# A change to a kernel

A Trainium2 kernel in raw Bass. Each change is traced through the code before it is run; then its result is given, and at the end why.

## The inputs

From the reference program:

~~~python
D_MODEL = 2048
BATCH = 1
SEQ = 256
DEPTH = 1
CHUNK = 64
Q_BLOCK = 128
SB_HEADS = 8
SB_HEAD_DIM = 128
D_SB = SB_HEADS * SB_HEAD_DIM
D_CONV = D_MODEL // 2
CONV_WIDTH = 31
D_FF = 4 * D_MODEL
EPS = 1e-6
IN_SPLITS = (D_SB, D_SB, D_SB, D_CONV, D_CONV, D_MODEL, D_MODEL)
D_IN = sum(IN_SPLITS)
MEM_LEN = 256
RMS_EPS = 1e-6
DN_HEAD_DIM = 128
DN_WIDTH = D_MODEL // 2
DN_HEADS = DN_WIDTH // DN_HEAD_DIM
DN_CONV = 4
DN_CHUNK = 64
RW_HEAD_DIM = 64
RW_WIDTH = D_MODEL - DN_WIDTH
RW_HEADS = RW_WIDTH // RW_HEAD_DIM
RW_DECAY_LORA = 64
RW_AAA_LORA = 64
RW_GATE_LORA = 128
RW_GN_EPS = 64e-5
DN_COLS = 4 * DN_WIDTH + 2 * DN_HEADS
RW_COLS = 3 * RW_WIDTH + RW_DECAY_LORA + RW_AAA_LORA + RW_GATE_LORA
IN_COLS = DN_COLS + RW_COLS
XA_HEADS = 4
XA_HEAD_DIM = 128
XA_WIDTH = XA_HEADS * XA_HEAD_DIM
FFN_HIDDEN = 4 * D_MODEL
_drawn_inputs = setup_inputs
def setup_inputs(seed=0):
    out = dict(first_inputs(seed))
    for name, value in second_inputs(seed + 1).items():
        if name != "x":
            out[name + "_2"] = value
    return out
def setup_inputs(seed=0):
    import zlib
    import numpy as np
    out = dict(_drawn_inputs(seed))
    spreads = {}
    factors = {'g_conv_ln': 3.865,
     'b_conv_ln': 4.654,
     'g_post_mix': 3.362,
     'g_pre_mlp': 3.772,
     'g_post_mlp': 4.06,
     'mix_norm_w_2': 4.854,
     'dn_norm_w_2': 64.0,
     'rw_w2_2': 64.0,
     'rw_a0_2': 5.393,
     'rw_a2_2': 5.964,
     'rw_k_k_2': 64.0,
     'rw_k_a_2': 8.0,
     'rw_ln_w_2': 175.908,
     'rw_ln_b_2': 200.0,
     'xa_norm_w_2': 42.911,
     'mem_norm_w_2': 43.053,
     'ffn_norm_w_2': 35.328,
     'final_norm_w_2': 21.082}
    for name, (base, spread) in spreads.items():
        noise = np.random.default_rng([zlib.crc32(name.encode()), seed]).standard_normal(out[name].shape)
        drawn = base * np.exp(spread * noise) if base else spread * noise
        out[name] = jnp.asarray(drawn.astype(out[name].dtype))
    for name, factor in factors.items():
        out[name] = (out[name] * factor).astype(out[name].dtype)
    return out
~~~

## The kernel

This version passes the check below. Parts that the changes do not touch are left out, as marked.

~~~python
from contextlib import ExitStack
import numpy as np
import concourse.bass as bass
from concourse import mybir
F32 = mybir.dt.float32
F32R = mybir.dt.float32r
ALU = mybir.AluOpType
ACT = mybir.ActivationFunctionType
AX = mybir.AxisListType
P = 128
T = 256
D = 2048
DT = D // P
EPS = 1e-6
PAD = 4
COLS = T + PAD
BW = 256
KG = 4
RING = 4
# ... lines 20 to 39 left out
LEVELS = 7
HALF = P // 2
# ... lines 42 to 47 left out
    before = (i[:, None] < i[None, :]).astype(np.float32)
# ... lines 49 to 65 left out
        self.k0, self.x_from, self.bias, self.tiles, self.norm = k0, x_from, bias, tiles, norm
# ... lines 67 to 69 left out
        self.groups = k // (P * self.kg)
        self.blocks = n // self.bw
        self.b0, self.s0, self.sum0, self.sq0 = plan.blocks, plan.slabs, plan.sums, plan.squares
# ... lines 73 to 87 left out
        self.sem, self.names, self.n = sem, names, 0
    def at(self, name, r=0):
        return r * len(self.names) + self.names.index(name) + 1
    def done(self, ins, name, r=0):
        self.n += 1
        assert self.at(name, r) == self.n, (name, r, self.names[(self.n - 1) % len(self.names)])
        ins.then_inc(self.sem, 1)
    def wait(self, eng, name, r=0):
        eng.wait_ge(self.sem, self.at(name, r))
class Plan:
    def __init__(self):
        self.blocks = self.slabs = self.sums = self.squares = self.halves = 0
        self.stages = []
def build_program(nc, a, out):
    plan = Plan()
    ctx = ExitStack()
    with ctx:
# ... lines 105 to 112 left out
        def sem(name):
            return ctx.enter_context(nc.semaphore(name))
        raw = at("raw", [P, RING, KG, BW], F32)
        hi = at("hi", [P, RING, KG, BW], F32R)
        lo = at("lo", [P, RING, KG, BW], F32R)
# ... lines 118 to 125 left out
        xb = at("xb", [P, DT, 2 * T], F32R)
        work_at = top[0]
        work = at("work", [P, 64, COLS], F32)
# ... lines 129 to 136 left out
        def const(name):
            return cst[:, CONSTS.index(name), :]
        def v1(name, i=0):
            return vec[:, V1[name] + i:V1[name] + i + 1]
        pg = ctx.enter_context(nc.psum_tensor("pg", [P, 2, 2, 2 * T], F32))
        p4 = ctx.enter_context(nc.psum_tensor("p4", [P, 4, 512], F32))
        ps = [p4[:, n] for n in range(4)]
        w_in = a["w_in"]
        TA, TB, TQ, TK, TV, TGS, TGC, TY = 0, 8, 16, 24, 32, 0, 40, 56
# ... lines 146 to 162 left out
        raw_in = [sem(f"raw_in{n}") for n in range(RING)]
        hi_ready = sem("hi_ready")
        lo_ready = sem("lo_ready")
        slab_used = sem("slab_used")
        half_out = sem("half_out")
        evacuated = sem("evacuated")
# ... lines 169 to 177 left out
        glu_sig, glu_u = sem("glu_sig"), sem("glu_u")
        att_z, att_zs, att_ln, att_sp, att_s, att_t = [sem("att_" + n) for n in ("z", "zs", "ln", "sp", "s", "t")]
        att_a, att_vt, att_o, att_hi, att_lo, att_vp = [sem("att_" + n) for n in ("a", "vt", "o", "hi", "lo", "vp")]
# ... lines 181 to 187 stand in the diff
        acc_turned, acc_added, acc_tile, acc_first = [sem("acc_" + n) for n in ("turned", "added", "tile", "first")]
        mem_sq, mem_sum, mem_rs, mem_hi, kv_out, kv_in = [sem(n) for n in ("mem_sq", "mem_sum", "mem_rs", "mem_hi",
                                                                           "kv_out", "kv_in")]
        MEM, MEM_SQ, MEM_SUM, MEM_RS, ADD_TMP = 32, 48, 50, 51, 52
        seq = {"dve": 0, "act": 0}
        def dve_link(ins):
            seq["dve"] += 1
            ins.then_inc(dve_seq, 1)
            nc.vector.wait_ge(dve_seq, seq["dve"])
# ... lines 197 to 200 left out
        def run_blocks(eng, n, unroll, body, after=None, each=None):
# ... lines 202 to 217 left out
        def load_weights(sp, g, part=0):
            w = g.w.rearrange("(k p) n -> p k n", p=P)
            def one(v, j):
                slot, turn, s = g.slab(v // g.unroll, v % g.unroll, j)
                k = g.k0 // P + j * KG
                sp.wait_ge(lo_ready, s + 1)
                sp.dma_start(raw[:, slot], w[:, k:k + KG, g.n0 + v * BW:g.n0 + (v + 1) * BW]).then_inc(raw_in[slot], 16)
# ... lines 225 to 231 left out
            def block(i, v):
                first = sp.snap(g.n0 + (i * g.unroll + v) * g.bw) if not isinstance(i, int) else g.n0 + (i * g.unroll + v) * g.bw
                for j in range(g.groups):
                    slot, turn, s = g.slab(i, v, j)
                    k = g.k0 // P + j * g.kg
                    sp.wait_ge(lo_ready, s + 1)
                    sp.dma_start(wide(raw[:, slot]) if g.tokens else raw[:, slot],
                                 w[:, k:k + g.kg, bass.ds(first, g.bw)]).then_inc(raw_in[slot], 16)
            run_blocks(sp, g.blocks, g.unroll, block)
        def split_hi_one(act, g, j):
            slot, turn, s = g.slab(0, 0, j)
            act.wait_ge(raw_in[slot], turn * 16 + 16)
            act.wait_ge(slab_used, s + 1)
            nc.scalar.activation(hi[:, slot], raw[:, slot], ACT.Copy).then_inc(hi_ready, 1)
        def split_lo_one(dve, g, j):
            slot, turn, s = g.slab(0, 0, j)
            dve.wait_ge(hi_ready, s + 1)
            nc.vector.tensor_tensor(lo[:, slot], raw[:, slot], hi[:, slot].bitcast(F32), ALU.subtract).then_inc(lo_ready, 1)
        def split_hi(act, g, i, v, each=None, left=0):
            for j in range(g.groups - left):
                slot, turn, s = g.slab(i, v, j)
                act.wait_ge(raw_in[slot], turn * 16 + 16)
                act.wait_ge(slab_used, s + 1)
                nc.scalar.activation(hi[:, slot, :, 0:g.tiles * P], raw[:, slot, :, 0:g.tiles * P], ACT.Copy).then_inc(hi_ready, 1)
                if each:
                    each()
        def take_half(act, g, i, v):
# ... lines 259 to 261 left out
            par = (g.b0 + v) % 2
            act.wait_ge(slab_used, g.slab(i, v, g.groups - 1)[2] + 1 + RING)
# ... lines 264 to 272 left out
        def gemm_act(act, g, after=None, follows=None, each=None, left=0, after_first=False):
# ... lines 274 to 285 left out
        def split_lo(dve, g, i, v, each=None, left=0):
            for j in range(g.groups - left):
                slot, turn, s = g.slab(i, v, j)
                dve.wait_ge(hi_ready, s + 1)
                wide_ = slice(0, g.tiles * P)
                nc.vector.tensor_tensor(lo[:, slot, :, wide_], raw[:, slot, :, wide_], hi[:, slot, :, wide_].bitcast(F32),
                                        ALU.subtract).then_inc(lo_ready, 1)
                if each:
                    each()
        def evacuate(dve, g, i, v):
            t = i * g.unroll + v
            par = (g.b0 + v) % 2
            into, tile, off = g.dst
            if g.tokens:
                dve.wait_ge(slab_used, g.slab(i, v, g.groups - 1)[2] + 1 + RING)
# ... lines 301 to 342 left out
            nc.vector.scalar_tensor_tensor(out=sq[:, :, :], in0=sq[:, :, :], scalar=0.0,
                                           in1=rs[:, None, :].to_broadcast([P, 2, T]), op0=ALU.max,
                                           op1=ALU.mult).then_inc(scaled, 1)
            dve.wait_ge(scaled, own_sq)
            nc.vector.tensor_tensor(sq[:, :, :], sq[:, :, :], sq[:, :, :], ALU.mult).then_inc(squared, 1)
            dve.wait_ge(squared, own_sq)
            nc.vector.tensor_copy(place, sq[:, :, :]).then_inc(rounded, 1)
# ... lines 350 to 362 stand in the diff
                after(n)
        def tokens_slab(pe, g, par, j, slot, s):
            first, last = j == 0, j == g.groups - 1
# ... lines 366 to 371 left out
            pe.wait_ge(lo_ready, s + 1 + RING)
# ... lines 373 to 376 left out
            ins.then_inc(slab_used, 1)
        def gemm_pe(pe, g, after=None, x_tiles=None, of=None, each=None, begun=0):
            def block(i, v, waits=False):
                par = (g.b0 + v) % 2
                k0 = begun if begun and not i and not v else 0
                pe.wait_ge(evacuated, g.b0 + i * g.unroll + v + 1)
                for j in range(g.groups):
                    slot, turn, s = g.slab(i, v, j)
# ... lines 385 to 387 left out
                    elif waits:
                        pe.wait_ge(x_ready, x_tiles + KG * (j + 1))
                    if g.tokens:
                        tokens_slab(pe, g, par, j, slot, s)
# ... lines 392 to 400 stand in the diff
                    pe.wait_ge(lo_ready, s + 1 + RING)
                    for t in range(g.tiles):
                        c = t * P
                        for k in range(k0, KG):
                            kk = g.x_from + j * KG + k
                            ins = nc.tensor.matmul(pg[:, par, t, 0:T], lhsT=lo[:, slot, k, c:c + P],
                                                   rhs=g.x[:, kk, 0:T], start=False,
                                                   stop=(j == g.groups - 1 and k == KG - 1))
                    ins.then_inc(slab_used, 1)
# ... lines 410 to 421 left out
        def first_act(act, j):
            act.wait_ge(resid_in[j], 16)
            for k in range(4 * j, 4 * j + 4):
                nc.scalar.activation(xb[:, k, 0:T], resid[:, k], ACT.Copy, scale=v1("g_pre_mix", k)).then_inc(first_hi, 1)
# ... lines 426 to 428 left out
        def first_dve(dve, j):
            for k in range(4 * j, 4 * j + 4):
                dve.wait_ge(first_hi, k + 1)
                nc.vector.scalar_tensor_tensor(out=xb[:, k, T:2 * T], in0=resid[:, k], scalar=v1("g_pre_mix", k),
                                               in1=xb[:, k, 0:T].bitcast(F32), op0=ALU.mult,
                                               op1=ALU.subtract).then_inc(x_ready, 1)
# ... lines 435 to 439 left out
        def norm_act(act, n, src, off, tile0, ready, k0=0):
# ... lines 441 to 490 left out
        def norm_pool(pool, n, each=None):
# ... lines 492 to 507 left out
        xm = small[:, 120:136]
# ... lines 509 to 518 left out
        def token_beside_act(act, g):
            def after(m):
# ... lines 521 to 546 left out
                ins = nc.vector.tensor_scalar(token_diag[:, t], const("ident"), token_inv[:, t:t + 1], None, ALU.mult)
# ... lines 548 to 599 left out
        def gained_beside_act(act, g, n, m, gain):
            def after(b):
# ... lines 602 to 626 left out
        def gained_beside_dve(dve, m, gain):
            def after(b):
# ... lines 629 to 633 left out
        def norm_pe(pe, n, k0=0, k1=DT):
# ... lines 635 to 662 left out
        def y_beside_act(act, g, e, n, weight):
            def after(m):
# ... lines 665 to 749 left out
        both = lambda name: const(name)[:, None, :].to_broadcast([P, 2, P])
        def att_pe(pe, m):
# ... lines 752 to 762 left out
            if m % 2 == 0:
# ... lines 764 to 772 left out
                nc.tensor.transpose(ps[2][:, 0:P], v[:, 0:P], const("ident"))
                nc.tensor.transpose(ps[2][:, P:T], v[:, P:T], const("ident")).then_inc(att_vp, 1)
# ... lines 775 to 780 left out
        def att_act(act, m):
            h = m // 2
            if m % 2 == 0 and h > 0:
                act.wait_ge(att_o, h)
                nc.scalar.activation(xb[:, h - 1, 0:T], ps[3][:, 0:T], ACT.Copy).then_inc(att_hi, 1)
            if h >= SB_H:
                return
            if m % 2 == 0:
# ... lines 789 to 791 left out
                nc.scalar.activation(vt[:, :, :], ps[2][:, 0:T].rearrange("p (a b) -> p a b", a=2),
                                     ACT.Copy).then_inc(att_vt, 1)
# ... lines 794 to 800 left out
        def att_dve(dve, m):
            h = m // 2
            if m % 2 == 0 and h > 0:
                dve.wait_ge(att_hi, h)
                nc.vector.tensor_tensor(xb[:, h - 1, T:2 * T], ps[3][:, 0:T], xb[:, h - 1, 0:T].bitcast(F32),
                                        ALU.subtract).then_inc(att_lo, 1)
            if h >= SB_H:
                return
            if m % 2 == 0:
# ... lines 810 to 814 left out
                dve_link(nc.vector.scalar_tensor_tensor(out=la[:, :], in0=zs[:, :], scalar=0.0, in1=la[:, :],
                                                        op0=ALU.max, op1=ALU.add))
                nc.vector.tensor_tensor(diag(la), diag(la), both("before"), ALU.mult).then_inc(att_sp, 1)
            else:
                dve.wait_ge(att_s, h + 1)
                dve_link(nc.vector.tensor_tensor(zs[:, :], zs[:, :], ps[1][:, 0:3 * P], ALU.subtract))
# ... lines 821 to 827 stand in the diff
            for c in range(c0, c1):
                ins = nc.tensor.matmul(ps[0][:, 0:T], lhsT=const("ones"), rhs=work[:, TY + c, PAD:COLS],
                                       start=(c == 0), stop=(c == 7))
# ... lines 831 to 839 left out
        def ln_act(act, m):
            if m == 0:
                act.wait_ge(ln_mid, 1)
                nc.scalar.activation(ln_tmp, conv_y, ACT.Square).then_inc(ln_sq, 1)
            if m == 2:
# ... lines 845 to 853 stand in the diff
            if m == 5:
                act.wait_ge(ln_f, 1)
                nc.scalar.activation(xb[:, 8:16, 0:T], conv_y, ACT.Copy).then_inc(ln_hi, 1)
        def ln_mid_dve(dve):
            dve.wait_ge(ln_sum, 1)
            nc.vector.scalar_tensor_tensor(out=conv_y, in0=ps[0][:, None, 0:T].to_broadcast([P, 8, T]),
                                           scalar=-1.0 / CV, in1=conv_y, op0=ALU.mult, op1=ALU.add).then_inc(ln_mid, 1)
        def ln_dve(dve, m):
            if m == 2:
# ... lines 863 to 875 stand in the diff
                                        ALU.subtract).then_inc(x_ready, 16)
        gates = lambda t0: work[:, t0:t0 + DT, PAD:COLS]
        def pair(x, m, a0=0, a1=T):
            return x[:, 2 * m:2 * m + 2, a0:a1]
        def gate_act(act, t0, m, done):
            nc.scalar.activation(pair(gates(t0), m), pair(gates(t0), m), ACT.Sigmoid).then_inc(done, 1)
        def merge_act(act, m):
            if m >= 0:
                act.wait_ge(merged, m + 1)
                nc.scalar.activation(pair(xa, m), pair(gates(TGS), m), ACT.Copy).then_inc(merged_hi, 1)
        def merge_dve(dve, m):
            if m >= 1:
                dve.wait_ge(merged_hi, m)
                nc.vector.tensor_tensor(pair(xa, m - 1, T, 2 * T), pair(gates(TGS), m - 1),
                                        pair(xa, m - 1).bitcast(F32), ALU.subtract).then_inc(x_ready, 2)
            if m < 8:
# ... lines 892 to 897 stand in the diff
            c = NV1 + V2[name] + i
            return vec[:, c:c + 1]
        w2in = a["w_in_2"]
        DQ, DK, DV, DZ, RR, RK, RV, RL, RG, GA, GB = 0, 8, 16, 24, 32, 40, 48, 56, 57, 58, 59
        g_dn = Gemm(plan, "dn", w2in, D, 0, 1024, xa, "normed", (work, DQ, PAD), norm=4)
        g_gab = Gemm(plan, "gab", w2in, D, 4096, BW, xa, "normed", (work, GA, PAD), tiles=1, norm=4)
# ... lines 904 to 907 left out
        g_rv = Gemm(plan, "rw v", w2in, D, 4112 + 2048, 1024, xa, "normed", (work, RV, PAD), norm=4)
        g_oa = Gemm(plan, "w_out dn", a["w_out_2"], D // 2, 0, D, xb, "add", (resid, 0, 0))
        g_ob = Gemm(plan, "w_out rw", a["w_out_2"], D // 2, 0, D, xb, "add", (resid, 0, 0), x_from=8, k0=D // 2)
        g_xq = Gemm(plan, "xa_q", a["xa_wq_2"], D, 0, 512, xa, "normed", (work, 8, PAD), norm=5)
        g_xo = Gemm(plan, "xa_o", a["xa_wo_2"], 512, 0, D, xb, "add", (resid, 0, 0))
# ... lines 913 to 921 left out
        slot = lambda name, n: over(name, [P, 8, P], "xb", 4096 * n)
# ... lines 923 to 951 left out
        rw_nm = [over(f"rw_nm{c}", [P, 8, HALF], "xa", 2048 * c) for c in range(2)]
# ... lines 953 to 955 left out
        rw_xx = over("rw_xx", [P, 2, 2, 4, HALF], "xa", 8192)
        rw_xt = over("rw_xt", [P, 8, P], "xa", 12288)
        rw_mat = {n: over("rw_" + n, [P, 8, P], "xa", 16384 + 4096 * i) for i, n in enumerate(("ba", "ka", "br", "kr"))}
        rw_g2 = over("rw_g2", [P, 1024], "xa", 20480)
        xs = over("xs", [P, 8, T], "work", 16 * COLS * 4)
        xp = over("xp", [P, 8, T], "work", 16 * COLS * 4 + 8192)
        xv = over("xv", [P, 4, 2, P], "work", 16 * COLS * 4 + 16384)
# ... lines 963 to 967 left out
        FOUR = {"a": (0, slice(0, 4)), "b": (1, slice(4, 8))}
        LOW, HIGH = slice(0, HALF), slice(HALF, P)
        half4 = lambda n: ps[n][:, 0:T].rearrange("p (b c) -> p b c", b=4)
        pair4 = lambda n: p4[:, 2 * n:2 * n + 2, T:2 * T].rearrange("p x (b c) -> p x b c", b=4)
        swapped = ((LOW, HIGH), (HIGH, LOW))
        def inverse_pe(pe, S, r, upper, nm, xx, tt):
            last = LEVELS - 1
            for l in range(LEVELS):
                for s_, (n, four) in FOUR.items():
                    if l < last:
                        (S.first if not l else S.pool or S.dve).wait(pe, f"m{l}{s_}", r)
                    if l:
                        S.dve.wait(pe, f"u{l - 1}{s_}", r)
# ... lines 981 to 990 left out
                                ins = nc.tensor.matmul(half4(2 * n)[h, m], lhsT=nm[0][h, 4 * n + m], rhs=const("ident")[h, h],
                                                       start=True, stop=True)
# ... lines 993 to 996 left out
                for s_, (n, four) in FOUR.items():
                    S.act.wait(pe, f"t{l}{s_}", r)
# ... lines 999 to 1011 left out
        def inverse_act(act, S, r, xx, tt, xt):
            yield
            for l in range(1, LEVELS):
                h = slice(0, P) if l + 1 < LEVELS else LOW
                for s_, (n, four) in FOUR.items():
                    S.pe.wait(act, f"t{l}{s_}", r)
                    if l > 1:
                        S.pe.wait(act, f"u{l - 1}{s_}", r)
                    S.act.done(nc.scalar.activation(tt[h, four], half4(2 * n)[h], ACT.Copy), f"t{l}{s_}", r)
                if l + 1 == LEVELS:
                    S.dve.wait(act, f"u{l - 1}b", r)
# ... lines 1023 to 1028 left out
        eye = masks[:, LEVELS - 1, None, :].to_broadcast([P, 4, HALF])
        def inverse_m0_dve(S, r, n_, nm):
            for s_, (n, four) in FOUR.items():
                S.first.done(nc.vector.tensor_tensor(nm[0][:, four], n_[:, four, LOW], mask(0), ALU.mult), f"m0{s_}", r)
        def inverse_x0_dve(dve, S, r, nm, xx):
            S.first.wait(dve, "m0b", r)
            for h, o in swapped:
# ... lines 1036 to 1044 stand in the diff
                        S.dve.done(nc.vector.tensor_tensor(nm[0][:, four], n_[:, four, LOW], mask(l + 1), ALU.mult),
                                   f"m{l + 1}{s_}", r)
                    if not l:
                        S.dve.done(nc.vector.tensor_tensor(xx[:, n, 0], eye, half4(2 * n), ALU.subtract), f"u0{s_}", r)
                yield
                if not l:
                    continue
                for s_, (n, four) in FOUR.items():
                    S.dve.wait(dve, f"u{l - 1}{s_}", r)
                    S.pe.wait(dve, f"u{l}{s_}", r)
                    if l < last:
                        ins = nc.vector.tensor_tensor(xx[:, n], xx[:, n], pair4(n), ALU.subtract)
                    else:
                        ins = nc.vector.tensor_scalar(xt[LOW, four, HIGH], half4(2 * n + 1)[LOW], -1.0, None, ALU.mult)
                    S.dve.done(ins, f"u{l}{s_}", r)
                yield
        class Trio:
            def __init__(self, name, pe, dve, act, pool=None):
                self.pool = Steps(sem(f"{name}_pool"), pool) if pool else None
                self.pe, self.dve, self.act = (Steps(sem(f"{name}_{e}"), x) for e, x in
                                               (("pe", pe), ("dve", dve), ("act", act)))
                self.first = self.dve
        all4 = p4[:, :, :].rearrange("p a (b c) -> p (a b) c", b=2)
        dn_tap, dn_acc, dn_sig, dn_silu = [sem("dn_" + n) for n in ("tap", "acc", "sig", "silu")]
# ... lines 1069 to 1158 left out
            L2.dve.done(nc.vector.tensor_tensor(k, k, l2_rn[:, 1:8:2], ALU.mult), "done", b)
# ... lines 1160 to 1240 left out
                nc.tensor.transpose(q2(0, n), col.to_broadcast([P, P]), const("ident"))
            for n, (hh, c) in enumerate(units):
                col = gt[:, 16 + 8 * c + H + hh:16 + 8 * c + H + hh + 1]
                ins = nc.tensor.transpose(q2(2, n), col.to_broadcast([P, P]), const("ident"))
# ... lines 1245 to 1262 left out
                ins = nc.tensor.transpose(q2(2, n), chunk(DV + H + hh, c), const("ident"))
# ... lines 1264 to 1266 left out
                ins = nc.tensor.transpose(q2(0, hh), chunk(DK + H + hh, 0), const("ident"))
# ... lines 1268 to 1300 left out
        def dn_act(act, r):
# ... lines 1302 to 1325 left out
            four = lambda n: ps[n].rearrange("p (b c) -> p b c", b=4)
# ... lines 1327 to 1406 left out
            DF.dve.done(nc.vector.tensor_tensor(dn_o, dn_o, work[:, DZ:DZ + 8, PAD:COLS], ALU.mult), "o2")
# ... lines 1408 to 1413 left out
            DF.dve.done(nc.vector.tensor_tensor(xb[:, 0:8, T:2 * T], dn_o, xb[:, 0:8, 0:T].bitcast(F32), ALU.subtract), "lo")
# ... lines 1415 to 1420 left out
        def step_of(gen):
            return lambda: next(gen, None)
# ... lines 1423 to 1430 left out
        lora_in, zeroed = sem("lora_in"), sem("zeroed")
        l_shifted, k_shifted, r_shifted, v_shifted = [sem(n + "_shifted") for n in "lkrv"]
# ... lines 1433 to 1437 left out
        def shift_dve(dve, g, first, shifted, m):
            dve.wait_ge(evacuated, g.b0 + m + 3)
            t0 = first + 2 * m
            dve_link(nc.vector.tensor_tensor(shift_d[:, :, :], work[:, t0:t0 + 2, PAD - 1:COLS - 1],
                                             work[:, t0:t0 + 2, PAD:COLS], ALU.subtract))
            for j in range(2):
                x = work[:, t0 + j, PAD:COLS]
                ins = nc.vector.scalar_tensor_tensor(out=x, in0=shift_d[:, j], scalar=v2("rw_mu_2", t0 - RR + j), in1=x,
                                                     op0=ALU.mult, op1=ALU.add)
            ins.then_inc(shifted, 1)
            dve.wait_ge(shifted, m + 1)
# ... lines 1449 to 1456 left out
                ins = nc.tensor.transpose(out[:, n * P:(n + 1) * P], chunk(RV + 2 * m + n // 2, n % 2), const("ident"))
# ... lines 1458 to 1570 left out
            RP.dve.done(nc.vector.tensor_tensor(rw_a[:, :, :], rw_a[:, :, :], rw_kk[:, :, :], ALU.mult), "ba")
# ... lines 1572 to 1598 left out
        MATS = [("ba", rw_a, rw_kk), ("ka", work[:, RK:RK + 8, PAD:COLS], rw_kk), ("br", rw_a, work[:, RR:RR + 8, PAD:COLS]),
                ("kr", work[:, RK:RK + 8, PAD:COLS], work[:, RR:RR + 8, PAD:COLS])]
        RW = Trio("rw", inv_pe, [x for x in inv_dve if x[0] == "u"], inv_act,
                  [f"m{l}{s_}" for l in range(1, LEVELS - 1) for s_ in "ab"] + ["br"])
        RW.first = Steps(sem("rw_first"), ["m0a", "m0b"])
# ... lines 1604 to 1614 left out
        def mat(pe, i, r):
            name, left, right = MATS[i]
            for hh, c in by_half:
# ... lines 1618 to 1622 left out
                o2 = o + 64 if i else o
# ... lines 1624 to 1629 left out
        def tail_values_pe(pe, r):
            ka, kr = rw_mat["ka"], rw_mat["kr"]
# ... lines 1632 to 1649 left out
        def tail_pe(pe, r):
            br = rw_mat["br"]
# ... lines 1652 to 1741 left out
        def ba_act(act, r, upper):
            ba, q = rw_mat["ba"], pgq(1) if r else quad(2)
            if not upper:
                RM.pe.wait(act, "ba", r)
                if r:
                    RW.pool.wait(act, f"m{LEVELS - 2}b", r - 1)
                    RW.first.wait(act, "m0b", r - 1)
                RM.act.done(nc.scalar.activation(ba[:, :, LOW], q[:, :, LOW], ACT.Copy), "ba", r)
            else:
                if r >= 2:
                    RW.pe.wait(act, f"t{LEVELS - 1}b", r - 2)
# ... lines 1753 to 1783 left out
        def rw_act(act, r, tails):
            for i, _ in enumerate(inverse_act(act, RW, r, rw_xx, rw_tt, rw_xt)):
# ... lines 1786 to 1791 left out
                if i == 7:
                    RM.pe.wait(act, "br", r)
# ... lines 1794 to 1801 left out
        def rw_dve(dve, r):
            masked = lambda name: (lambda o, i, p_, c_: nc.vector.tensor_tensor(
                o, i, const(name)[p_, None, c_].to_broadcast([64, 8, c_.stop - c_.start]), ALU.mult))
# ... lines 1805 to 1812 stand in the diff
                if i == 6:
                    RM.pe.wait(dve, "ka", r)
                    RM.dve.done(two_parts(masked("before"), "ka", pgq(0)), "ka", r)
                if i == 8:
                    RM.pe.wait(dve, "kr", r)
                    RM.dve.done(two_parts(masked("incl"), "kr", pgq(0)), "kr", r)
                if i == 10 and r < 3:
                    RM.act.wait(dve, "ba", r + 1)
                    RW.pe.wait(dve, f"t{LEVELS - 3}b", r)
                    inverse_m0_dve(RW, r + 1, rw_mat["ba"], rw_nm)
            if r == 3:
                for j in range(8):
                    ins = nc.vector.tensor_scalar(rw_bn[:, j], rw_bn[:, j], v2("rw_ln_b_2", j), None, ALU.add)
# ... lines 1826 to 1838 stand in the diff
                    elif r:
                        RW.pe.wait(pool, f"t{LEVELS - 2}{s_}", r - 1)
                    if l == 2:
                        RW.dve.wait(pool, f"u0{s_}", r)
                    RW.pool.done(nc.gpsimd.tensor_tensor(rw_nm[l % 2][:, four], rw_mat["ba"][:, four, LOW], mask(l),
                                                         ALU.mult), f"m{l}{s_}", r)
            RM.act.wait(pool, "br", r)
            br = rw_mat["br"]
# ... lines 1847 to 1875 left out
        def rwn_dve(dve):
# ... lines 1877 to 1892 left out
            RN.pe.wait(dve, "gate")
            RN.dve.done(nc.vector.tensor_tensor(rw_r, rw_r, all4, ALU.mult), "y4")
            yield from skip(3)
# ... lines 1896 to 1907 stand in the diff
                for m in range(2):
                    ins = nc.tensor.matmul(all4[:, 2 * h + m], lhsT=chunk(8 + h, m), rhs=work[:, h, PAD:COLS], start=True,
                                           stop=True)
            XA_.pe.done(ins, f"s{q}")
        def values_pe(pe):
            for n in range(8):
# ... lines 1914 to 1934 stand in the diff
            norm_total(pe, n)
            yield
            yield
            yield
            pe.wait_ge(kv_in, 16)
            scores_pe(pe, 0)
            yield
# ... lines 1942 to 1948 stand in the diff
            for t in range(2):
                for k in range(2):
                    nc.tensor.matmul(pg[:, g_xo.b0 % 2, t, :], lhsT=hi[:, slot, k, t * P:(t + 1) * P], rhs=xb[:, k, :],
                                     start=(k == 0), stop=False)
            pe.wait_ge(lo_ready, s + 1 + RING)
            for t in range(2):
                for k in range(2):
                    nc.tensor.matmul(pg[:, g_xo.b0 % 2, t, 0:T], lhsT=lo[:, slot, k, t * P:(t + 1) * P], rhs=xb[:, k, 0:T],
# ... lines 1957 to 1977 stand in the diff
            norm_root(act, n)
# ... lines 1979 to 2008 stand in the diff
            yield
# ... lines 2010 to 2023 stand in the diff
            assert V1["g_pre_mix"] == 0
            sp.dma_start(vec[:, 0:DT], a["vecs"][:, 0:DT]).then_inc(gain_in, 16)
            first = load_weights(sp, g_glu, 1)
# ... lines 2027 to 2040 left out
        def _(pool):
# ... lines 2042 to 2067 left out
            RN.dve.wait(pool, "lo")
            pool.dma_start(final_row[:, :, PAD:COLS], a["final_row"]).then_inc(final_in, 16)
        @block.scalar
        def _(act):
# ... lines 2072 to 2159 left out
            core = dn_core(act, gates_act, dn_act, dnf_act, rwp_act)
# ... lines 2161 to 2193 left out
        def _(dve):
# ... lines 2195 to 2292 left out
            core = dn_core(dve, gates_dve, dn_dve, dnf_dve, rwp_dve)
# ... lines 2294 to 2297 left out
            def after_k(m):
                if not m:
                    z_dve(dve, 3)
                    dve.wait_ge(z_done, 4)
                shift_dve(dve, g_rk, RK, k_shifted, m)
                if not m:
# ... lines 2304 to 2310 stand in the diff
            tail = rwn_dve(dve)
            gemm_dve(dve, g_oa, follows=g_ob, each=step_of(tail))
            rest_of(tail)
            gemm_dve(dve, g_ob, gained_beside_dve(dve, 3, xa_gain), follows=g_xq, left=2)
            for k in range(DT - 4, DT):
                if k == DT - 2:
# ... lines 2317 to 2323 stand in the diff
                if k == DT - 2:
                    split_lo_one(dve, ff2[0], 2)
                gained_dve(dve, 4, ffn_gain, k)
            split_lo_one(dve, ff2[0], 3)
# ... lines 2328 to 2343 left out
        def _(pe):
# ... lines 2345 to 2389 left out
            core = dn_core(pe, gates_pe, dn_pe, dnf_pe, rwp_pe)
# ... lines 2391 to 2398 left out
            DF.dve.wait(pe, "lo")
            tail = rwn_pe(pe)
            gemm_pe(pe, g_oa, each=step_of(tail))
            rest_of(tail)
            RN.dve.wait(pe, "lo")
# ... lines 2404 to 2410 stand in the diff
                yield from skip(7)
                yield from resid_turn_pe(pe)
            gemm_pe(pe, ff2[0], x_tiles=128, each=step_of(ffn_steps()))
            for n, g in enumerate(ff2[1:]):
                gemm_pe(pe, g, of=None if n % 2 else ff2[n])
def kernel(**inputs):
# ... lines 2417 to 2420 left out
    def tiles(x):
# ... lines 2422 to 2444 left out
~~~

## The check

Each version is built for the chip and then run in the instruction-level simulator with its race detector on. The run must end, and the outputs must be finite and agree with the reference within bounds. A version can fail by a data race, a semaphore race, a deadlock, NaN or inf, wrong values, a read of memory that it has not written, or a refusal by the build. The simulator fills memory that was never written with NaN and refuses most reads of bytes that still belong to an earlier tile.

## Change 1, to the kernel above

~~~diff
--- before.py
+++ after.py
@@ -181,7 +181,7 @@
         conv_done, merged_hi, merged = sem("conv_done"), sem("merged_hi"), sem("merged")
         gate_sb, gate_cv = sem("gate_sb"), sem("gate_cv")
         ln_sum, ln_mid, ln_sq, ln_var, ln_std = [sem("ln_" + n) for n in ("sum", "mid", "sq", "var", "std")]
-        ln_y, ln_sig, ln_f, ln_hi = [sem("ln_" + n) for n in ("y", "sig", "f", "hi")]
+        ln_y, ln_z, ln_sig, ln_f, ln_hi = [sem("ln_" + n) for n in ("y", "z", "sig", "f", "hi")]
         out_weighted, out_act, out_dve, out_done = [sem("out_" + n) for n in ("weighted", "act", "dve", "done")]
         final_in = sem("final_in")
         masks_in, mem_in = sem("masks_in"), sem("mem_in")
@@ -350,13 +350,15 @@
             dve.wait_ge(rounded, own_sq)
             rest = into[:, bass.ds(tile + 2 * t, 2), T:2 * T]
             nc.vector.tensor_tensor(rest, sq[:, :, :], place.bitcast(F32), ALU.subtract).then_inc(evacuated, 1)
-        def gemm_dve(dve, g, after=None, follows=None, each=None, left=0):
+        def gemm_dve(dve, g, after=None, follows=None, each=None, left=0, ahead=None):
             def block(i, v):
                 split_lo(dve, g, i, v + 1, each)
                 evacuate(dve, g, i, v)
             run_blocks(dve, g.blocks - 1, g.unroll, block, after, each)
             if follows:
                 split_lo(dve, follows, 0, 0, each, left)
+            if ahead:
+                ahead()
             n = g.blocks - 1
             evacuate(dve, g, n // g.unroll, n % g.unroll)
             if after:
@@ -392,9 +394,14 @@
                         if each:
                             each()
                         continue
-                    for t in range(g.tiles):
+                    for k, t in [(k, t) for k in range(k0, KG) for t in range(2)] if k0 else []:
+                        if not t:
+                            XA_.dve.wait(pe, f"lo{k}")
+                        nc.tensor.matmul(pg[:, par, t, :], lhsT=hi[:, slot, k, t * P:(t + 1) * P], rhs=g.x[:, k, :],
+                                         start=False, stop=False)
+                    for t in range(0 if k0 else g.tiles):
                         c = t * P
-                        for k in range(k0, KG):
+                        for k in range(KG):
                             kk = g.x_from + j * KG + k
                             nc.tensor.matmul(pg[:, par, t, :], lhsT=hi[:, slot, k, c:c + P], rhs=g.x[:, kk, :],
                                              start=(j == 0 and k == 0), stop=False)
@@ -821,7 +828,7 @@
                 nc.vector.tensor_tensor(diag(zs), diag(zs), both("before_big"), ALU.add).then_inc(att_t, 1)
         CV = D // 2
         conv_y = work[:, TY:TY + 8, PAD:COLS]
-        ln_tmp = work[:, 16:24, PAD:COLS]
+        ln_tmp, ln_affine = work[:, 16:24, PAD:COLS], work[:, TK:TK + 8, PAD:COLS]
         def ln_sum_pe(pe, c0, c1):
             pe.wait_ge(conv_done, 1)
             pe.wait_ge(att_zs, SB_H)
@@ -845,9 +852,9 @@
                 act.wait_ge(ln_var, 1)
                 act_link(nc.scalar.activation(rs[:, :], ps[1][:, 0:T], ACT.Ln, scale=1.0 / CV, bias=EPS))
                 nc.scalar.activation(rs[:, :], rs[:, :], ACT.Exp, scale=-0.5).then_inc(ln_std, 1)
-            if m == 3:
+            if m in (3, 4):
                 act.wait_ge(ln_y, 1)
-                for c in range(8):
+                for c in range(4 * (m - 3), 4 * (m - 2)):
                     ins = nc.scalar.activation(work[:, 16 + c, PAD:COLS], work[:, TY + c, PAD:COLS], ACT.Sigmoid,
                                                scale=v1("g_conv_ln", c), bias=v1("b_conv_ln", c))
                 ins.then_inc(ln_sig, 1)
@@ -863,13 +870,16 @@
                 dve.wait_ge(ln_std, 1)
                 nc.vector.tensor_tensor(conv_y, conv_y, rs[:, None, :].to_broadcast([P, 8, T]),
                                         ALU.mult).then_inc(ln_y, 1)
+            if m == 3:
+                dve.wait_ge(ln_y, 1)
+                for c in range(8):
+                    ins = nc.vector.tensor_scalar(work[:, TK + c, PAD:COLS], work[:, TY + c, PAD:COLS],
+                                                  v1("g_conv_ln", c), v1("b_conv_ln", c), ALU.mult, ALU.add)
+                ins.then_inc(ln_z, 1)
             if m == 4:
-                dve.wait_ge(ln_sig, 1)
-                for c in range(8):
-                    ins = nc.vector.tensor_scalar(work[:, TY + c, PAD:COLS], work[:, TY + c, PAD:COLS],
-                                                  v1("g_conv_ln", c), v1("b_conv_ln", c), ALU.mult, ALU.add)
-                dve_link(ins)
-                nc.vector.tensor_tensor(conv_y, conv_y, ln_tmp, ALU.mult).then_inc(ln_f, 1)
+                dve.wait_ge(ln_sig, 2)
+                dve.wait_ge(ln_z, 1)
+                nc.vector.tensor_tensor(conv_y, ln_affine, ln_tmp, ALU.mult).then_inc(ln_f, 1)
             if m == 6:
                 dve.wait_ge(ln_hi, 1)
                 nc.vector.tensor_tensor(xb[:, 8:16, T:2 * T], conv_y, xb[:, 8:16, 0:T].bitcast(F32),
@@ -892,6 +902,8 @@
                 dve.wait_ge(evacuated, g_cvo.b0 + m + 3)
                 nc.vector.tensor_tensor(pair(gates(TGS), m), pair(gates(TGS), m), pair(gates(TGC), m),
                                         ALU.add).then_inc(merged, 1)
+        def last_slab(g):
+            return g.s0 + g.blocks * g.groups - 1
         def blocks_out(eng, g):
             eng.wait_ge(evacuated, g.b0 + g.blocks + 2)
         def v2(name, i=0):
@@ -1036,9 +1048,15 @@
                 ins = nc.vector.tensor_tensor(xx[o, :, 1], masks[h, LEVELS - 1, None, None, :].to_broadcast([HALF, 2, 4, HALF]),
                                               nm[0][h].rearrange("p (n m) c -> p n m c", n=2), ALU.subtract)
             dve_link(ins)
-        def inverse_dve(dve, S, r, n_, nm, xx, xt):
+        def inverse_first_dve(dve, S, r, xx):
+            for s_, (n, four) in FOUR.items():
+                S.pe.wait(dve, f"t0{s_}", r)
+                S.dve.done(nc.vector.tensor_tensor(xx[:, n, 0], eye, half4(2 * n), ALU.subtract), f"u0{s_}", r)
+        def inverse_dve(dve, S, r, n_, nm, xx, xt, begun=False):
             last = LEVELS - 1
-            for l in range(LEVELS):
+            if begun:
+                yield
+            for l in range(1 if begun else 0, LEVELS):
                 for s_, (n, four) in FOUR.items():
                     S.pe.wait(dve, f"t{l}{s_}", r)
                     if l + 1 < last and not S.pool:
@@ -1805,8 +1823,8 @@
             if r:
                 RW.act.wait(dve, "xt", r - 1)
                 inverse_x0_dve(dve, RW, r, rw_nm, rw_xx)
-            for i, _ in enumerate(inverse_dve(dve, RW, r, rw_mat["ba"], rw_nm, rw_xx, rw_xt)):
-                if not i and not r:
+            for i, _ in enumerate(inverse_dve(dve, RW, r, rw_mat["ba"], rw_nm, rw_xx, rw_xt, begun=not r)):
+                if i == 2 and not r:
                     shift_dve(dve, g_rv, RV, v_shifted, 3)
                 if i == 4 and not r:
                     RP.dve.done(nc.vector.tensor_tensor(rw_bn[:, 6:8], rw_bn[:, 6:8], rw_v[:, 6:8], ALU.mult), "bn3")
@@ -1826,13 +1844,20 @@
                 dve_link(ins)
         def rw_pool(pool, r):
             if not r:
-                blocks_out(pool, g_rv)
-                for m in ("ka", "br", "kr"):
-                    nc.gpsimd.memset(rw_mat[m][HIGH, :, LOW], 0.0)
-                nc.gpsimd.memset(rw_xt[HIGH, :, LOW], 0.0).then_inc(zeroed, 1)
+                pool.wait_ge(slab_used, last_slab(g_rv) + RING)
+                for z in (rw_mat["ka"], rw_xt):
+                    ins = nc.gpsimd.memset(z[HIGH, :, LOW], 0.0)
+                ins.then_inc(zeroed, 1)
                 pool.wait_ge(zeroed, 1)
             RM.act.wait(pool, "ba", r)
             for l in range(1, LEVELS - 1):
+                if l == 2 and not r:
+                    RW.pool.wait(pool, "m1b", r)
+                    pool.wait_ge(slab_used, last_slab(g_rv) + 1 + RING)
+                    for m in ("br", "kr"):
+                        ins = nc.gpsimd.memset(rw_mat[m][HIGH, :, LOW], 0.0)
+                    ins.then_inc(zeroed, 1)
+                    pool.wait_ge(zeroed, 2)
                 for s_, (n, four) in FOUR.items():
                     if l > 1:
                         RW.pe.wait(pool, f"t{l - 2}{s_}", r)
@@ -1896,12 +1921,13 @@
             RN.act.wait(dve, "hi")
             RN.dve.done(nc.vector.tensor_tensor(xb[:, 8:16, T:2 * T], rw_r, xb[:, 8:16, 0:T].bitcast(F32), ALU.subtract),
                         "lo")
-        XA_ = Trio("xat", ["s0", "v", "p0", "s1", "o0", "p1", "o1"],
-                   ["nmax0", "div0", "p0", "nmax1", "lo0", "div1", "p1", "lo1"],
-                   ["exp0", "v", "exp1", "hi0", "hi1"])
+        XA_ = Trio("xat", ["s0", "v", "p0", "p1", "o0", "s1", "o1", "p2", "o2", "p3", "o3"],
+                   ["nmax0", "div0", "div1", "p0", "p1", "nmax1", "lo0", "lo1", "div2", "p2", "div3", "p3", "lo2", "lo3"],
+                   ["exp0", "exp1", "v", "hi0", "hi1", "exp2", "exp3", "hi2", "hi3"])
         four = lambda q: slice(4 * q, 4 * q + 4)
+        two = lambda h: slice(2 * h, 2 * h + 2)
         heads = lambda q: (2 * q, 2 * q + 1)
-        xo_psum = lambda q: pg[:, 1, q].rearrange("p (h t) -> p h t", h=2)
+        xo_psum = lambda h: pg[:, 1, h % 2, h // 2 * T:h // 2 * T + T]
         def scores_pe(pe, q):
             pe.wait_ge(evacuated, g_xq.b0 + q + 1 + 2)
             for h in heads(q):
@@ -1914,21 +1940,18 @@
                 ins = nc.tensor.transpose(p4[:, 2 + n // 4, (n % 4) * P:(n % 4 + 1) * P], chunk(4 + n // 2, n % 2),
                                           const("ident"))
             XA_.pe.done(ins, "v")
-        def turn_pe(pe, q):
-            XA_.dve.wait(pe, f"div{q}")
+        def turn_pe(pe, h):
+            XA_.dve.wait(pe, f"div{h}")
             for kh in range(2):
-                for h in heads(q):
-                    for m in range(2):
-                        ins = nc.tensor.transpose(all4[:, 4 * q + 2 * kh + h % 2, m * P:(m + 1) * P],
-                                                  xs[:, 2 * h + m, kh * P:(kh + 1) * P], const("ident"))
-            XA_.pe.done(ins, f"p{q}")
-        def outputs_pe(pe, q):
-            XA_.dve.wait(pe, f"p{q}")
-            for h in heads(q):
-                for kh in range(2):
-                    ins = nc.tensor.matmul(xo_psum(q)[:, h % 2], lhsT=xv[:, h, kh], rhs=xp[:, 4 * q + 2 * kh + h % 2],
-                                           start=(kh == 0), stop=(kh == 1))
-            XA_.pe.done(ins, f"o{q}")
+                for m in range(2):
+                    ins = nc.tensor.transpose(all4[:, 2 * h + kh, m * P:(m + 1) * P], xs[:, 2 * h + m, kh * P:(kh + 1) * P],
+                                              const("ident"))
+            XA_.pe.done(ins, f"p{h}")
+        def outputs_pe(pe, h):
+            XA_.dve.wait(pe, f"p{h}")
+            for kh in range(2):
+                ins = nc.tensor.matmul(xo_psum(h), lhsT=xv[:, h, kh], rhs=xp[:, 2 * h + kh], start=(kh == 0), stop=(kh == 1))
+            XA_.pe.done(ins, f"o{h}")
         def xat_beside_pe(pe, n):
             yield
             yield
@@ -1942,7 +1965,7 @@
             values_pe(pe)
             yield
         def begin_xo_pe(pe):
-            XA_.dve.wait(pe, "lo0")
+            XA_.dve.wait(pe, "lo1")
             pe.wait_ge(evacuated, g_xo.b0 + 1)
             slot, turn, s = g_xo.slab(0, 0, 0)
             pe.wait_ge(hi_ready, s + 1)
@@ -1957,21 +1980,25 @@
                                      start=False, stop=False)
         def xat_pe(pe):
             turn_pe(pe, 0)
+            turn_pe(pe, 1)
             XA_.act.wait(pe, "v")
+            outputs_pe(pe, 0)
             scores_pe(pe, 1)
-            outputs_pe(pe, 0)
+            outputs_pe(pe, 1)
             begin_xo_pe(pe)
-            turn_pe(pe, 1)
-            outputs_pe(pe, 1)
-        def xat_exp(act, q):
-            XA_.dve.wait(act, f"nmax{q}")
-            for i in range(4 * q, 4 * q + 4):
+            turn_pe(pe, 2)
+            outputs_pe(pe, 2)
+            turn_pe(pe, 3)
+            outputs_pe(pe, 3)
+        def xat_exp(act, h):
+            XA_.dve.wait(act, f"nmax{h // 2}")
+            for i in range(2 * h, 2 * h + 2):
                 ins = nc.scalar.activation(xs[:, i], all4[:, i], ACT.Exp, scale=XA_D ** -0.5, bias=xm[:, i:i + 1],
                                            accum_out=xm[:, 8 + i:9 + i])
-            XA_.act.done(ins, f"exp{q}")
-        def xat_hi(act, q):
-            XA_.pe.wait(act, f"o{q}")
-            XA_.act.done(nc.scalar.activation(xb[:, 2 * q:2 * q + 2, 0:T], xo_psum(q), ACT.Copy), f"hi{q}")
+            XA_.act.done(ins, f"exp{h}")
+        def xat_hi(act, h):
+            XA_.pe.wait(act, f"o{h}")
+            XA_.act.done(nc.scalar.activation(xb[:, h, 0:T], xo_psum(h), ACT.Copy), f"hi{h}")
         def xat_beside_act(act, n):
             yield
             yield
@@ -1979,30 +2006,34 @@
             yield
             yield
             xat_exp(act, 0)
+            xat_exp(act, 1)
             XA_.pe.wait(act, "v")
             XA_.act.done(nc.scalar.activation(xv[:, :, :, :].rearrange("p h m d -> p (h m) d"), quad(2), ACT.Copy), "v")
             yield
         def xat_act(act):
-            xat_exp(act, 1)
-            xat_hi(act, 0)
-            xat_hi(act, 1)
+            for h in (0, 1):
+                xat_hi(act, h)
+            for h in (2, 3):
+                xat_exp(act, h)
+            for h in (2, 3):
+                xat_hi(act, h)
         def xat_max(dve, q):
             XA_.pe.wait(dve, f"s{q}")
             dve_link(nc.vector.tensor_reduce(xm[:, four(q)], all4[:, four(q)], AX.X, ALU.max))
             XA_.dve.done(nc.vector.tensor_scalar(xm[:, four(q)], xm[:, four(q)], -XA_D ** -0.5, None, ALU.mult), f"nmax{q}")
-        def xat_div(dve, q):
-            inverse = xm[:, 8 + 4 * q:12 + 4 * q]
-            XA_.act.wait(dve, f"exp{q}")
+        def xat_div(dve, h):
+            inverse = xm[:, 8 + 2 * h:10 + 2 * h]
+            XA_.act.wait(dve, f"exp{h}")
             dve_link(nc.vector.reciprocal(inverse, inverse))
-            XA_.dve.done(nc.vector.tensor_tensor(xs[:, four(q)], xs[:, four(q)], inverse[:, :, None].to_broadcast([P, 4, T]),
-                                                 ALU.mult), f"div{q}")
-        def xat_turned(dve, q):
-            XA_.pe.wait(dve, f"p{q}")
-            XA_.dve.done(nc.vector.tensor_copy(xp[:, four(q)], all4[:, four(q)]), f"p{q}")
-        def xat_lo(dve, q):
-            XA_.act.wait(dve, f"hi{q}")
-            XA_.dve.done(nc.vector.tensor_tensor(xb[:, 2 * q:2 * q + 2, T:2 * T], xo_psum(q),
-                                                 xb[:, 2 * q:2 * q + 2, 0:T].bitcast(F32), ALU.subtract), f"lo{q}")
+            XA_.dve.done(nc.vector.tensor_tensor(xs[:, two(h)], xs[:, two(h)], inverse[:, :, None].to_broadcast([P, 2, T]),
+                                                 ALU.mult), f"div{h}")
+        def xat_turned(dve, h):
+            XA_.pe.wait(dve, f"p{h}")
+            XA_.dve.done(nc.vector.tensor_copy(xp[:, two(h)], all4[:, two(h)]), f"p{h}")
+        def xat_lo(dve, h):
+            XA_.act.wait(dve, f"hi{h}")
+            XA_.dve.done(nc.vector.tensor_tensor(xb[:, h, T:2 * T], xo_psum(h), xb[:, h, 0:T].bitcast(F32),
+                                                 ALU.subtract), f"lo{h}")
         def xat_beside_dve(dve):
             yield
             yield
@@ -2010,14 +2041,18 @@
             yield
             xat_max(dve, 0)
             xat_div(dve, 0)
+            xat_div(dve, 1)
             yield
         def xat_dve(dve):
-            xat_turned(dve, 0)
+            xat_turned(dve, 1)
             xat_max(dve, 1)
-            xat_lo(dve, 0)
-            xat_div(dve, 1)
-            xat_turned(dve, 1)
-            xat_lo(dve, 1)
+            for h in (0, 1):
+                xat_lo(dve, h)
+            for h in (2, 3):
+                xat_div(dve, h)
+                xat_turned(dve, h)
+            for h in (2, 3):
+                xat_lo(dve, h)
         block = ctx.enter_context(nc.Block())
         @block.sync
         def _(sp):
@@ -2304,7 +2339,8 @@
                     shift_dve(dve, g_rl, RL, l_shifted, 0)
             gemm_dve(dve, g_rk, after_k, follows=g_rr, each=step_of(core))
             gemm_dve(dve, g_rr, lambda m: shift_dve(dve, g_rr, RR, r_shifted, m), follows=g_rv, each=step_of(core))
-            gemm_dve(dve, g_rv, lambda m: shift_dve(dve, g_rv, RV, v_shifted, m) if m < 3 else None, follows=g_oa, each=step_of(core))
+            gemm_dve(dve, g_rv, lambda m: shift_dve(dve, g_rv, RV, v_shifted, m) if m < 3 else None, follows=g_oa, each=step_of(core),
+                     ahead=lambda: inverse_first_dve(dve, RW, 0, rw_xx))
             rest_of(core)
             for r in range(4):
                 rw_dve(dve, r)
@@ -2317,7 +2353,8 @@
                     split_lo_one(dve, g_xq, 2)
                 gained_dve(dve, 3, xa_gain, k)
             split_lo_one(dve, g_xq, 3)
-            gemm_dve(dve, g_xq, follows=g_xo, each=step_of(xat_beside_dve(dve)))
+            gemm_dve(dve, g_xq, follows=g_xo, each=step_of(xat_beside_dve(dve)),
+                     ahead=lambda: xat_turned(dve, 0))
             xat_dve(dve)
             gemm_dve(dve, g_xo, gained_beside_dve(dve, 4, ffn_gain), follows=ff2[0], left=2)
             for k in range(DT - 4, DT):
@@ -2404,7 +2441,6 @@
             gemm_pe(pe, g_ob)
             gemm_pe(pe, g_xq, x_tiles=112, each=step_of(xat_beside_pe(pe, 5)))
             xat_pe(pe)
-            XA_.dve.wait(pe, "lo1")
             gemm_pe(pe, g_xo, each=lambda: None, begun=2)
             def ffn_steps():
                 yield from total_later(pe, 6, 4)
~~~

### Trace

1. Hunks in order.
- Semaphores: `ln_z` added.
- `gemm_dve`: `ahead` runs before the last `evacuate`.
- `gemm_pe`: with `k0`, the hi matmuls go k-major and wait `lo{k}`.
- LayerNorm: `ln_affine` is work tiles 24 to 31; ACT does the sigmoid in two parts; DVE applies the affine at m 3.
- `last_slab` helper.
- `inverse_first_dve` and `begun`: `u0` moves out of `inverse_dve`; the V shift moves from i 0 to i 2.
- `rw_pool`: memsets split, gated by `slab_used`.
- `XA_` step lists, `xo_psum`, `turn_pe`, `outputs_pe`, `xat_*`: per head instead of per pair, on p4, pg parity 1, xs, xp, xb.
- `xat_pe`: `outputs_pe(0)` now precedes `scores_pe(1)`.
- Callers: two `ahead=` lambdas; the PE wait on `lo1` before `g_xo` removed.

2. LayerNorm. Sigmoid parts: m=3 takes c 0..3, m=4 takes c 4..7, and `ln_sig` reaches 2, which DVE awaits. Could the affine overwrite something the sigmoid reads? It reads TY and writes TK, while the sigmoid reads TY and writes 16..23. The product waits `ln_z` 1 and `ln_sig` 2. Does anything still read K? `ln_sum_pe` waits `att_zs` for all SB_H heads, and the affine follows `ln_y`, so the K products are behind it as far as printed. Closed.

3. RWKV inverse. With `begun`, the generator yields once and then starts at l=1, so yield 0 stands for the old l=0 yield and indices 4, 6, 8, 10 keep their places. `u0a`, `u0b` are done once, in order, before `u1`. For r=0 they come from `ahead`; for r>0 from l=0. Where PE issues `t0` for r=0 relative to the last g_rv block is in lines left out. The consumers of `v_shifted` on PE are left out too; the DVE use at i 4 still follows the shift at i 2.

4. Pool memsets. xa is 16 tiles of 512 fp32, 2048 bytes each. `ka` is at 20480, tiles 10 and 11; `rw_xt` at 12288, tiles 6 and 7. `br` at 24576 and `kr` at 28672 are tiles 12 to 15, the last slab's operands. A finished slab s leaves `slab_used` at s+1+RING. The first wait, `last_slab(g_rv) + RING`, means slab last-1 is finished, covering tiles 0 to 11. The second adds one, covering 12 to 15. `zeroed` goes 1 then 2. Each region is cleared only after its matmul readers complete.

5. Step lists of `XA_`. PE issues s0, v, p0, p1, o0, s1, o1, p2, o2, p3, o3: equal to the list. DVE: nmax0, div0, div1 beside, p0 in `ahead`, then p1, nmax1, lo0, lo1, div2, p2, div3, p3, lo2, lo3: equal. ACT: exp0, exp1, v, hi0, hi1, exp2, exp3, hi2, hi3: equal. The assertion in `done` holds.

6. Does DVE reach div0 before `ahead`? g_xq has 2 blocks and 4 groups. `xat_beside_dve` has four yields before `xat_max`. Split steps for block 1 give four `each` calls, and the single group of g_xo gives the fifth, which runs max0, div0, div1. Then `ahead` waits p0. PE finishes g_xq's block 1, whose splits are done, and issues p0. No cycle.

7. p4 banks. Turning head h writes all4 2h and 2h+1, exactly bank h. div{h} follows exp{h}, the last reader of those scores; xat_max read them before nmax. `scores_pe(1)` writes banks 2 and 3 after ACT `v` has emptied them. No overlap.

8. `gemm_pe` with k0=2: g_xo has one group. Hi pairs are (2,0),(2,1),(3,0),(3,1), with lo2 awaited before k=2 and lo3 before k=3. The lo loop reads `xb[:, kk, 0:T]` after them. The removed `lo1` wait is replaced, and `begin_xo_pe` waits the per-head `lo1`, covering heads 0 and 1.

9. pg under the new order. `xo_psum(h)` is `pg[:, 1, h % 2, ...]`. `begin_xo_pe` accumulates in `pg[:, g_xo.b0 % 2]` between outputs, which only works with g_xo.b0 even. The Gemms g_xq and g_xo are declared consecutively and g_xq has two blocks, so g_xq.b0 is even; block 1 has par 1. Block 1 of g_xq therefore sits in pg[:,1,0] and pg[:,1,1] until its evacuation.

10. What orders `outputs_pe(0)` after that evacuation? Formerly `scores_pe(1)` came first with `pe.wait_ge(evacuated, g_xq.b0 + q + 1 + 2)`, that is b0+4. Block m evacuated gives b0+m+3, so b0+4 is block 1 evacuated. Now PE before o0 waits only div0, div1, ACT `v` and `XA_.dve.wait(pe, "p0")`. On DVE, div0 and div1 run in the fifth `each`, and p0 runs in `ahead()`, immediately before `evacuate` of block n=1. All these waits can be met with the evacuation not begun.

11. Does ACT's `take_half` save it? It waits `slab_used` of the last slab, and PE has no wait on it before o0 in the printed lines; ACT's `v` is issued from an `each` step of the beside generator, so it does not signal the last half being taken. The evacuation body for a normed block is left out, but `evacuated` is the semaphore by which `gemm_pe` frees a pg parity, so pg is live until it rises. The first `outputs_pe(0)` matmul has start true on pg[:,1,0,0:T], which overwrites 256 columns of block 1's tile 0, the query rows of head 2. The Trainium skill's PSUM page adds that a TensorE write and a VectorE or ScalarE read of one bank and quadrant at once is a collision, with nothing arbitrating.

12. Later use of the same bank: o2 starts on pg[:,1,0,256:512] after p2, which DVE issues after lo0 and lo1, and lo0 follows ACT hi0. The start clears bits, not head 0's data, already consumed. That place closes.

13. Weighing: steps 2 to 8 and 12 show no printed fault. Step 10 is an unordered PE write against the DVE (and possibly ACT) read of pg parity 1, exposed whatever the timing to a detector that follows semaphores. Damaged queries would be a consequence, but the race should be reported first. The forecast is a data race between `outputs_pe(0)` and the last g_xq evacuation.

Verdict before the run: it fails with a data race (chance of passing: 8 in 100).

### Result

The version failed with a data race.

~~~text
PsumBankConflict: PSUM bank conflict (core 0): PE WRITE(pg) and the earlier Activation READ(pg) both use PSUM bank 2, partitions 0-31, and nothing orders them: the earlier instruction is Activation instruction #1379 and engine PE is only synchronized with Activation instructions through #1378.
Prior Instruction I-6595 : ACT Activation wait:S[evacuated]>=161 out=[dt.float32@half_52_set:[[512, 128], [1, 512]]] in=[dt.float32@pg_set+1280:[[2048, 128], [512, 2], [1, 256]], 0, 1, 0] func=ActivationFunctionType.Copy  update:S[half_out]++1
Current Instruction I-24025 :  PE Matmult wait:S[xat_dve]>=4 out=[dt.float32@pg_set+1024:[[2048, 128], [1, 256]]] in=[dt.float32@xp_111_set:[[2048, 128], [1, 256]], dt.float32@xv_112_set:[[1024, 128], [1, 128]]] start_tensor_calc=True stop_tensor_calc=False tile_size=(128, 128) tile_position=(0, 0) 
~~~

## Trying a fix

Step 10 found this fault: PE's wait `xat_dve>=4` is `p0`, and `pg_set+1024` is head 0's output in bank 2. The unordered read, Activation #1379 updating `half_out`, is likely `take_half`, raised in step 11. PE must await `evacuated` before `outputs_pe(pe, 0)`.

~~~diff
--- before.py
+++ after.py
@@ -1983,4 +1983,5 @@
             turn_pe(pe, 1)
             XA_.act.wait(pe, "v")
+            blocks_out(pe, g_xq)
             outputs_pe(pe, 0)
             scores_pe(pe, 1)
~~~

`blocks_out(pe, g_xq)` waits for `g_xq.b0 + 4`, the count that `scores_pe(pe, 1)` awaited before `outputs_pe` in the passing order. No cycle is added: DVE's `ahead` needs only `p0`, which PE issues earlier, and the evacuation needs no `o0`. The step lists keep their order. The per-head tail after `o0` has not yet been exercised, so a second fault there is the main risk, but its printed waits close. Chance of passing: 90 in 100.

The patched version passed the check.

The pass confirms that the added wait orders the `o0` write and that the per-head tail runs clean; the patched version was not run on a chip. It cures the fault. It gives up the overlap of `outputs_pe(pe, 0)` with g_xq's last evacuation, while `xat_turned(dve, 0)` stays in `ahead`. Calling `scores_pe(pe, 1)` first, with the PE list changed to match, would reuse the wait there. That the evacuation needs no `o0` leaned on left-out lines; the run ended without a deadlock, which bears it out.

## Why change 1 failed

The deciding rule, from the message and the Trainium skill's PSUM page, is per bank and quadrant, so disjoint columns still collide. Before the change, `scores_pe(pe, 1)` came first and `xat_turned(dve, 0)` followed `gemm_dve`. The change took away both: `o0` lost the `evacuated` wait ahead of it, and its remaining wait, `p0`, is now met from `ahead`, before the last evacuation. That `evacuated` covers the ACT read rests on left-out lines, supported by the pass. The page records a hardware error and wrong reads, so a chip run would be expected to go wrong if the accesses overlap (not run).

The trace in hindsight. The forecast was right. Step 10 decided it, by setting the old `evacuated` wait against `p0` in `ahead`; step 11 added that `take_half` has no ordering with `o0`. Step 13 ranks the DVE read first and ACT as only "possibly"; the message names the ACT read, so the DVE pair is likely but unreported. Step 11's claim that `v` does not cover the last half rested on left-out lines; the message settles it. Step 2 leaned on left-out readers of K, and step 3 on left-out lines for where PE issues `t0` and for the consumers of `v_shifted`; the patched version keeps those edits and passes. It also keeps what steps 4, 8 and 12 closed.

To carry over. When a PE step that writes PSUM which another engine still reads is moved ahead of another step, or a step whose count it awaits is moved ahead of those reads, list the waits that are lost. Check that the remaining ones still follow every such read, here the last evacuation and the ACT half read, by bank and quadrant and not by column.
